# A change to a kernel

A Trainium2 kernel in Tile. Each change is traced through the code before it is run; then its result is given, and at the end why.

## The inputs

From the reference program:

~~~python
D_MODEL = 1024
BATCH = 1
SEQ = 2048
DEPTH = 1
GRID_W = 64
CTX_LEN = 256
D_MIX = D_MODEL
F_WIDTH = D_MIX // 4
N_FGROUPS = 4
FGROUP_DIM = F_WIDTH // N_FGROUPS
SSD_WIDTH = D_MIX - F_WIDTH
SSD_HEAD_DIM = 64
SSD_HEADS = SSD_WIDTH // SSD_HEAD_DIM
SSD_GROUPS = 4
HEADS_PER_GROUP = SSD_HEADS // SSD_GROUPS
D_STATE = 128
BC_WIDTH = SSD_GROUPS * D_STATE
CONV_DIM = SSD_WIDTH + 2 * BC_WIDTH
D_CONV = 7
CHUNK = 128
XBC_OFF = F_WIDTH + SSD_WIDTH
IN_WIDTH = XBC_OFF + CONV_DIM + 2 * SSD_HEADS
D_FF = -(-8 * D_MODEL // (3 * 256)) * 256
N_MOD = 6
EPS = 1e-6
kernel_name = 'fourier_ssd_hybrid_prefix_block'
_drawn_inputs = setup_inputs
def setup_inputs(seed: int = 0) -> dict:
    key = jax.random.key(seed)
    ks = jax.random.split(key, 24)
    nrm = lambda k, shape, fan_in: jax.random.normal(k, shape, jnp.float32) * fan_in ** -0.5
    gain = lambda k, n: 1.0 + 0.05 * jax.random.normal(k, (DEPTH, n), jnp.float32)
    dt0 = jnp.exp(jax.random.uniform(ks[10], (DEPTH, 2, SSD_HEADS), jnp.float32)
                  * (math.log(0.1) - math.log(0.001)) + math.log(0.001))
    return {
        'x': jax.random.normal(ks[0], (BATCH, SEQ, D_MODEL), jnp.float32),
        'c': jax.random.normal(ks[1], (BATCH, D_MODEL), jnp.float32),
        'ctx': jax.random.normal(ks[2], (BATCH, CTX_LEN, D_MODEL), jnp.float32),
        'c_ctx': jax.random.normal(ks[3], (D_MODEL,), jnp.float32),
        'w_ada': nrm(ks[4], (DEPTH, D_MODEL, N_MOD * D_MODEL), D_MODEL),
        'b_ada': 0.01 * jax.random.normal(ks[5], (DEPTH, N_MOD * D_MODEL), jnp.float32),
        'g_pre_mix': gain(ks[6], D_MODEL),
        'g_post_mix': gain(ks[7], D_MODEL),
        'g_pre_ffn': gain(ks[8], D_MODEL),
        'g_post_ffn': gain(ks[9], D_MODEL),
        'w_in': nrm(ks[11], (DEPTH, D_MODEL, IN_WIDTH), D_MODEL),
        'conv_w': nrm(ks[12], (DEPTH, CONV_DIM, D_CONV), D_CONV),
        'conv_b': 0.01 * jax.random.normal(ks[13], (DEPTH, CONV_DIM), jnp.float32),
        'dt_bias': dt0 + jnp.log(-jnp.expm1(-dt0)),
        'a_log': jnp.log(jax.random.uniform(ks[14], (DEPTH, 2, SSD_HEADS), jnp.float32, 1.0, 16.0)),
        'd_skip': 1.0 + 0.1 * jax.random.normal(ks[15], (DEPTH, SSD_HEADS), jnp.float32),
        'g_ssd': gain(ks[16], SSD_WIDTH),
        'w_out': nrm(ks[17], (DEPTH, D_MIX, D_MODEL), D_MIX),
        'w_gate': nrm(ks[18], (DEPTH, D_MODEL, D_FF), D_MODEL),
        'w_up': nrm(ks[19], (DEPTH, D_MODEL, D_FF), D_MODEL),
        'w_down': nrm(ks[20], (DEPTH, D_FF, D_MODEL), D_FF),
    }
def setup_inputs(seed=0):
    import zlib
    import numpy as np
    out = dict(_drawn_inputs(seed))
    spreads = {}
    factors = {'ctx': 5.439, 'c_ctx': 3.494, 'b_ada': 3.351, 'conv_b': 8.0, 'd_skip': 27.769}
    for name, (base, spread) in spreads.items():
        noise = np.random.default_rng([zlib.crc32(name.encode()), seed]).standard_normal(out[name].shape)
        drawn = base * np.exp(spread * noise) if base else spread * noise
        out[name] = __import__('jax').numpy.asarray(drawn.astype(out[name].dtype))
    for name, factor in factors.items():
        out[name] = (out[name] * factor).astype(out[name].dtype)
    return out
~~~

## The kernel

This version passes the check below. Parts that the changes do not touch are left out, as marked.

~~~python
import heapq
import math
from contextlib import ExitStack
from types import SimpleNamespace
import numpy as np
import concourse.bass as bass
import concourse.tile as tile
from concourse import mybir
from concourse._compat import with_exitstack
F32 = mybir.dt.float32
F32R = mybir.dt.float32r
BF16 = mybir.dt.bfloat16
I32 = mybir.dt.int32
AF = mybir.ActivationFunctionType
ALU = mybir.AluOpType
PSUM = bass.MemoryType.PSUM
DRAM = bass.MemoryType.DRAM
P = 128
D = 1024
KD = D // P
SEQ = 2048
CTX = 256
NCH = SEQ // P
HALF = 1024
# ... lines 25 to 27 left out
NH = 12
HD = 64
# ... lines 30 to 32 left out
DFF = 2816
NF = DFF // P
# ... lines 35 to 59 left out
class Pace:
    def __init__(self):
        self.now, self.t, self.busy, self.heap, self.count = 0.0, 0.0, {}, [], 0
        self.window, self.hurry, self.issued, self.forced = False, False, 0, 0
# ... lines 64 to 79 left out
    def step(self, chain):
        self.t = chain.t
        wait = next(chain.gen, self)
        chain.done = wait is self
        chain.t = self.t + (0.0 if chain.done else wait or 0.0)
        self.t = self.now
# ... lines 86 to 106 left out
class Paced:
    def __init__(self, engine, name, pace):
        self.engine, self.name, self.pace, self.table = engine, name, pace, None
    def __getattr__(self, op):
        issue = getattr(self.engine, op)
        def call(out, *args, **kw):
# ... lines 113 to 118 left out
            elif self.name == "ACT":
                cost = 0.19 + n * 0.00075
                table = args[1] if op == "activation" and args[1] in (AF.Silu, AF.Exp, AF.Sigmoid, AF.Ln) else None
                if table not in (None, self.table):
                    self.table, cost = table, cost + 1.3
            elif self.name == "DVE":
# ... lines 125 to 130 left out
@with_exitstack
def fourier_ssd_block(ctx, tc, a, dbg=None):
    nc = tc.nc
    pace = Pace()
    V, S, G, T = (Paced(e, n, pace) for e, n in
# ... lines 136 to 142 stand in the diff
    w_ada = a["w_ada"].rearrange("l d c -> (l d) c")
    w_out = a["w_out"].rearrange("l d c -> (l d) c")
    w_gate = a["w_gate"].rearrange("l (k p) c -> p (l k) c", p=P)
    w_up = a["w_up"].rearrange("l (k p) c -> p (l k) c", p=P)
# ... lines 147 to 159 stand in the diff
        return px.tile([P, 2, 512], F32, tag="y", name="y", bufs=1)
    def bank():
        return px.tile([P, 512], F32, tag="a", name="a")
    def act(slot, dt=F32R, shape=(P, KD, 512)):
        return ap.tile(list(shape), dt, tag=slot, name="act" + slot)
    def scratch(name, shape):
        return dp.tile(shape, F32, tag=name, name=name)
    def wload(src, shape):
        raw = wp.tile(shape, F32, tag="raw", name="raw", bufs=4)
        dma(raw, src)
        return raw
    def wparts(raw, shape, engine=V, first=None, pool=wp, tags=("hi", "lo")):
        hi = pool.tile(shape, F32R, tag=tags[0], name="hi")
        (first.tensor_copy if first else S.copy)(hi, raw)
        lo = pool.tile(shape, F32R, tag=tags[1], name="lo")
        engine.tensor_tensor(lo, raw, hi.bitcast(F32), op=ALU.subtract)
# ... lines 176 to 208 stand in the diff
        for _ in range(n):
            if next(gen, 0) == 0:
                return
    idle = iter(())
    ident = cp.tile([P, P], F32, name="ident")
# ... lines 214 to 220 left out
    def load_rows(pool, src, tags=("xt",) * 4):
        xt = []
        for t, rows in enumerate(src):
            xx = pool.tile([P, D], F32, tag=tags[t], name="xt", bufs=4 if tags[t] == "xt" else 2)
            dma(xx, rows)
            xt.append(xx)
        return xt
    def norm_steps(pool, xt, junk="v"):
        n = len(xt)
        ssq = pool.tile([P, 4], F32, tag="ssq", name="ssq")
        for t in range(n):
            jk = pool.tile([P, D], BF16, tag=junk, name="junk")
# ... lines 233 to 239 stand in the diff
            yield
    def modulate_steps(pool, xt, hi, lo, scol, shcol, psum, tags=("v",), share=False, ks=range(KD)):
        n = len(xt)
        w = n * P
        for k in ks:
            ps = psum()
            for t in range(n):
                T.transpose(ps[:, t * P : (t + 1) * P], xt[t][:, k * P : (k + 1) * P], ident)
            v = pool.tile([P, 512], F32, tag=tags[k % len(tags)], name="v")
            S.activation(v[:, 0:w], ps[:, 0:w], AF.Identity, bias=shcol[:, k : k + 1], scale=scol[:, k : k + 1])
            V.tensor_copy(hi[:, k, 0:w], v[:, 0:w])
            (G if share and k % 4 in (1, 2) else V).tensor_tensor(lo[:, k, 0:w], v[:, 0:w], hi[:, k, 0:w].bitcast(F32),
                                                        op=ALU.subtract)
            yield
    def section_rows(sec, i=0):
        base = 0 if sec == 2 else sec * HALF + i * 512
        src = ctx_d if sec == 2 else x_d
        return [src[base + t * P : base + (t + 1) * P, :] for t in range(2 if sec == 2 else 4)]
# ... lines 258 to 280 left out
    wa = [[act(t, F32, (P, 4, 2, 512)) for _ in range(2)] for t in "BC"]
    def ada_load(half, kb):
        src = w_ada[kb * P : (kb + 1) * P, 0 : 2 * D].rearrange("p (q h c) -> h p q c", q=2, h=2)
# ... lines 284 to 306 left out
    mods_d = [scratch(f"mod{i}", [1, D]) for i in range(4)]
# ... lines 308 to 311 left out
                wa = wp.tile([P, D], F32, tag="raw", name="adaw", bufs=4)
# ... lines 313 to 323 left out
            br = wp.tile([1, D], F32, tag="raw", name="br", bufs=4)
# ... lines 325 to 332 left out
                gr = wp.tile([1, D], F32, tag="raw", name="gr", bufs=4)
# ... lines 334 to 355 left out
        (hi, lo), (xh, xl, n) = w, acts
        for j, (wt, xx) in enumerate(((hi, xh), (hi, xl), (lo, xh))):
            T.matmul(ps[:, i, 0:n], wt[:, k, :], xx[:, k, 0:n], start=k == 0 and j == 0, stop=k == KD - 1 and j == 2)
    def project(w, acts, half=None, beside=None):
        ps = mm()
# ... lines 361 to 376 left out
        ps = pair()
        for i, (xh, xl, n) in enumerate(acts):
# ... lines 379 to 401 left out
        S.activation(u, u, AF.Sigmoid, scale=-1.0)
# ... lines 403 to 407 left out
        V.tensor_tensor(z, u, z, op=ALU.mult)
        yield
        V.tensor_tensor(u, z, z, op=ALU.mult)
# ... lines 411 to 422 left out
        V.tensor_tensor(v3(da), v3(dt), b24(aneg), op=ALU.mult)
        yield
        ps = bank()
# ... lines 426 to 457 left out
        acc = g_.tile([P, n], F32, tag="acc" if long else "sc", name="acc")
# ... lines 459 to 477 left out
        st = g_.tile([P, HALF], F32, tag="tok", name="tok")[:, 0:n]
# ... lines 479 to 489 left out
        res = []
# ... lines 491 to 524 left out
        for hh in range(2):
# ... lines 526 to 545 left out
        xt = g_.tile([P, NH * HD], F32, tag="l_x", name="l_x")
# ... lines 547 to 564 left out
        c0, end = 8 * sec, min(NCH - 1, 8 * sec + 8)
# ... lines 566 to 597 left out
    def fourier_steps():
        tt = act("B", F32, (P, 4, 4, 256))
        wk = act("B", F32, (P, 4, 4, 256))
        for fb in range(2):
# ... lines 602 to 605 left out
            for j in range(4):
# ... lines 607 to 615 left out
                for ps_ in ((1, 2), (3,)) if j else ():
                    turned = []
                    for i, p in enumerate(ps_):
                        th = -2 * math.pi * j * p / 16
                        xx, tm, tn = tt[:, p, j, :], wk[:, 3, 2 * i, :], wk[:, 3, 2 * i + 1, :]
# ... lines 621 to 628 left out
            fo = wk[:, 0:2].rearrange("p a b c -> p (a b c)")
            fov = fo.rearrange("p (l q r) -> p r q l", q=4, r=4)
            for p in range(4):
                kf = g_.tile([P, 4, 2, P], F32, tag="xt", name="kf", bufs=4)
                dma(kf, a["k_f"][:, p])
                gg = g_.tile([P, 4, 256], F32, tag="xt", name="gg", bufs=4)
# ... lines 635 to 647 left out
    blocks = group("z", 0)[:4] + [("dt", 0, 2)]
# ... lines 649 to 652 left out
    blocks += x_[:5] + [("dt", 0, 0)] + x_[5:] + group("C", 0)
    u_, b_, x_, z_ = group("u", 1), group("B", 1), group("x", 1), group("z", 1)
    cl = group("C", 1)
    blocks += u_ + [("dt", 0, 1)] + b_ + x_
    blocks += [cl[0], z_[0], cl[1], z_[1], cl[2], cl[3]] + z_[2:]
    def modulated(sec, xt, slot, *how):
        s = 1 if sec == 2 else 0
        hi, lo = act(slot), act(slot)
        return (hi, lo, len(xt) * P), modulate_steps(g_, xt, hi, lo, scc[:, s, :], shc[:, s, :], *how)
    wraw, wq = {}, {}
    def want(bi):
        if bi < len(blocks) and blocks[bi][0] != "dt":
            kind, j, sec = blocks[bi]
            c0 = off[kind] + j * P
            wraw[bi] = wload(w_in[:, :, c0 : c0 + P], [P, KD, P])
    def split(bi, *engines, **where):
# ... lines 669 to 692 stand in the diff
    mcol = cp.tile([P, 16], F32, name="mcol")
    wo_hi, wo_lo, hs = [], [], {}
    ordered = {mybir.EngineType.PE, mybir.EngineType.DVE, mybir.EngineType.Activation, mybir.EngineType.Pool}
    def chunk_loads(c, fourier=True):
        ch = SimpleNamespace(c=c)
        s, i = divmod(c, 8)
        cs = slice(i * P, (i + 1) * P)
        ch.xt, ch.bt = load_tok(c)
        ch.hf = g_.tile([P, NH * HD], F32, tag="lh", name="l_h", bufs=1)
        dma(ch.hf, hin_d[c])
        ch.bT = g_.tile([P, BB, P], F32, tag="v", name="l_bT")
        dma(ch.bT, bT_d[s].rearrange("g n q -> n g q")[:, :, cs])
        ch.cT = g_.tile([P, CB, P], F32, tag="l_cT", name="l_cT")
        dma(ch.cT, cT_d[s].rearrange("g n q -> n g q")[:, :, cs])
        off = g_.tile([P, D], F32, tag="u", name="off")
        ch.off = off[:, 0 : NH * HD]
        ch.fch = off[:, NH * HD :].rearrange("p (j q) -> p j q", j=2)
# ... lines 710 to 715 left out
    def gate_load(ch):
        s, i = divmod(ch.c, 8)
        src = szT_d[s].rearrange("j f q -> f j q")[:, :, i * P : (i + 1) * P]
        ch.sz = g_.tile([P, ZB, P], F32, tag="tok", name="l_sz")
# ... lines 720 to 727 left out
        ch.ab = []
        for g in range(NG):
            ab = g_.tile([P, 2, HPG, P], F32, tag="xt", name="ab", bufs=4)
# ... lines 731 to 734 left out
        ch.yh = wp.tile([P, KD, P], F32R, tag="hi", name="yh")
        ch.yl = wp.tile([P, KD, P], F32R, tag="lo", name="yl")
# ... lines 737 to 739 left out
        ch.h = hs["b"]
# ... lines 741 to 745 left out
        ps = bank()
# ... lines 747 to 749 left out
        ch.sc = g_.tile([P, NG, P], F32, tag="sc", name="sc")
        S.copy(ch.sc.rearrange("p g q -> p (g q)"), ps)
        ch.dg = g_.tile([P, NG, P], F32, tag="v", name="dg")
        G.tensor_tensor(ch.dg, ch.sc, ident.unsqueeze(1).to_broadcast([P, NG, P]), op=ALU.mult)
    def state_terms(ch):
        ch.offb = g_.tile([P, NH * HD], F32, tag="adacc", name="offb", bufs=1)
# ... lines 756 to 760 left out
        for hh in range(2):
# ... lines 762 to 766 left out
        ps = pair()
        for hh in range(2):
# ... lines 769 to 786 left out
        V.reduce_sum(ds, ch.dg, axis=mybir.AxisListType.X)
# ... lines 788 to 790 left out
        V.tensor_tensor(dq, dq, dsk, op=ALU.add)
        yield
        G.tensor_tensor(ch.off, ch.off, ch.offb, op=ALU.add)
        G.tensor_tensor(heads(ch.offb), heads(ch.xt), hb(dq), op=ALU.mult)
        G.tensor_tensor(ch.off, ch.off, ch.offb, op=ALU.add)
# ... lines 796 to 821 left out
        ch.yT = pair().rearrange("p a b -> p (a b)")
# ... lines 823 to 829 left out
        ch.yg = g_.tile([P, ZB, P], F32, tag="acc", name="yg")
# ... lines 831 to 833 left out
    def gate_split(ch):
        V.tensor_tensor(ch.yl[:, 2:, :], ch.yg, ch.yh[:, 2:, :].bitcast(F32), op=ALU.subtract)
        ch.sq = ch.off.rearrange("p (j q) -> p j q", j=ZB)
        S.activation(ch.sq, ch.yg, AF.Square)
    def square_sums(ch):
        sq = ch.sq
        V.tensor_tensor(sq[:, 0:3], sq[:, 0:3], sq[:, 3:6], op=ALU.add)
        V.tensor_tensor(sq[:, 0], sq[:, 0], sq[:, 1], op=ALU.add)
        V.tensor_tensor(sq[:, 0], sq[:, 0], sq[:, 2], op=ALU.add)
    def out_mm(ps, ch, ks, n):
        for k in ks:
            for j, (a_, w_) in enumerate(((ch.yh, wo_hi[n]), (ch.yl, wo_hi[n]), (ch.yh, wo_lo[n]))):
                T.matmul(ps[:, n, :], a_[:, k, :], w_[:, k, :], start=k == ks[0] and j == 0,
                         stop=k == ks[-1] and j == 2)
    def fourier_mm(ch):
        ch.pf = mm()
        for n in range(2):
            out_mm(ch.pf, ch, (0, 1), n)
# ... lines 852 to 921 stand in the diff
        state_prep(ch)
        yield 2.0
        steps(scores(ch))
        yield
# ... lines 926 to 928 left out
    def chunk_step(c, ch, nx, pv, ppv):
# ... lines 930 to 932 left out
        if nx:
            decay_loads(nx)
            gate_load(nx)
        r2 = mix_out(pv) if pv else idle
# ... lines 937 to 943 stand in the diff
            w, st, sk = weights(nx), state_terms(nx), skip_terms(nx)
        steps(r2, 2)
        gate(ch)
        steps(score)
        if ppv:
# ... lines 949 to 978 stand in the diff
        for _ in range(6):
# ... lines 980 to 997 stand in the diff
        dma(raw, w_out[2 * kp * P : 2 * (kp + 1) * P, n * 512 : (n + 1) * 512].rearrange("(k p) c -> p k c", p=P))
        return raw
    def load_wo(n, slot):
        wo_hi.append(act(slot))
        wo_lo.append(act(slot))
        for kp in range(KD // 2):
            raw = wo_raw.pop(0) if n else wo_load(n, kp)
            for kk in range(2):
                k = 2 * kp + kk
                g = ones[:, 0:1] if k < 2 else gssd[:, k - 2 : k - 1]
                S.activation(wo_hi[n][:, k, :], raw[:, kk, :], AF.Copy, scale=g)
                V.scalar_tensor_tensor(wo_lo[n][:, k, :], raw[:, kk, :], g, wo_hi[n][:, k, :].bitcast(F32),
                                       ALU.mult, ALU.subtract)
                yield
        if n == 0:
            wo_raw.extend(wo_load(1, kp) for kp in range(KD // 2))
# ... lines 1014 to 1017 left out
    def post_mix_rows():
        hs["gmix"] = g_.tile([P, D], F32, tag="dtp", name="gmix", bufs=1)
# ... lines 1020 to 1037 left out
    first = range(4)
    with tc.manual_schedule(engines=ordered):
# ... lines 1040 to 1108 left out
        turn = [0]
# ... lines 1110 to 1147 left out
        chains, splits, scan, prep1, begun = {}, {}, {}, {}, {}
# ... lines 1149 to 1188 left out
        while bi < nblk:
            kind, j, sec = blocks[bi]
            if kind == "dt":
                pace.drain(*[chains[b] for b in chains if blocks[b][0] == "dt"])
# ... lines 1193 to 1206 left out
            if bi == first1:
                b1 = after(bi, 1)
                want(after(bi, 3))
                pz = [mm(), mm()]
                pace.drain(splits[b1])
# ... lines 1212 to 1222 left out
            if bi == plain[-3]:
                pace.window = None
                pace.drain(ada)
                pace.drain(*[chains[b] for b in chains if blocks[b][0] != "z"], scan[1])
# ... lines 1227 to 1232 left out
            if bi == plain[-1]:
# ... lines 1234 to 1236 left out
                wo1 = load_wo(1, "C")
            if after(bi, 1) == first1:
                ps = project(wq.pop(bi), acts[sec], lambda: begun.update({1: True}))
            elif bi == plain[-1]:
                ps = project(wq.pop(bi), acts[sec], beside=wo1)
            else:
                ps = project(wq.pop(bi), acts[sec])
            finish_block(bi, ps)
            if kind == "x" and j == XB - 1:
                scan[sec] = pace.start(when(lambda sec=sec: settled("xB", sec), scan_steps(sec)), 8.0)
            bi += 1
        fourier_split(pend[0])
        pace.window = None
# ... lines 1250 to 1364 stand in the diff
                ws = [next_w() for _ in range(2 if end and fp == NF // 2 - 2 else 1)]
                order_ft = [(2 * fp + ff, t) for ff in range(2 * len(ws)) for t in range(4)]
                if fp + len(ws) == NF // 2:
# ... lines 1368 to 1394 stand in the diff
    import concourse.bacc as _bacc
    from concourse.bass_utils import run_bass_kernel_spmd as _run
    nc = _bacc.Bacc("TRN2", target_bir_lowering=False, num_devices=1, dynamic_dma_scratch_size=1024)
    arrays, args = {}, {}
    consts = shape_constants()
    for name in _INS + list(consts):
        arr = np.ascontiguousarray(consts[name] if name in consts else inputs[name])
        arrays[f"in_{name}_dram"] = arr
        args[name] = nc.dram_tensor(f"in_{name}_dram", arr.shape, mybir.dt.from_np(arr.dtype), kind="ExternalInput").ap()
    args["out"] = nc.dram_tensor("out_0_dram", (1, SEQ, D), F32, kind="ExternalOutput").ap()
# ... lines 1405 to 1408 left out
~~~

## The check

Each version is built for the chip and then run in the instruction-level simulator with its race detector on. The run must end, and the outputs must be finite and agree with the reference within bounds. A version can fail by a data race, a semaphore race, a deadlock, NaN or inf, wrong values, a read of memory that it has not written, or a refusal by the build. The simulator fills memory that was never written with NaN and refuses most reads of bytes that still belong to an earlier tile. Tile gives a tile its slot at its first write; tiles of one tag take their slots in the order in which the code first writes them, while other ready work may be reordered; a deadlock over slots is found when the kernel is built.

## Change 1, to the kernel above

~~~diff
--- before.py
+++ after.py
@@ -136,7 +136,6 @@
                   ((nc.vector, "DVE"), (nc.scalar, "ACT"), (nc.gpsimd, "POOL"), (nc.tensor, "PE")))
     dma = nc.sync.dma_start
     put = nc.scalar.dma_start
-    stop_after = (dbg or {}).get("stop")
     x_d = a["x"].rearrange("b t d -> (b t) d")
     ctx_d = a["ctx"].rearrange("b t d -> (b t) d")
     w_in = a["w_in"].rearrange("l (k p) c -> p (l k) c", p=P)
@@ -147,13 +146,15 @@
     w_down = a["w_down"].rearrange("l d c -> (l d) c")
     out_d = a["out"].rearrange("b t d -> (b t) d")
     cp = ctx.enter_context(tc.tile_pool(name="cp", bufs=1))
+    sm = ctx.enter_context(tc.tile_pool(name="sm", bufs=1))
     dp = ctx.enter_context(tc.tile_pool(name="dp", bufs=1, space=DRAM))
     pm = ctx.enter_context(tc.tile_pool(name="pm", bufs=2, space=PSUM))
     ap = ctx.enter_context(tc.tile_pool(name="ap", bufs=2))
     wp = ctx.enter_context(tc.tile_pool(name="wp", bufs=2))
     gs = ExitStack()
     g_ = gs.enter_context(tc.tile_pool(name="g", bufs=2))
-    px = gs.enter_context(tc.tile_pool(name="px", bufs=2, space=PSUM))
+    pxs = ExitStack()
+    px = pxs.enter_context(tc.tile_pool(name="px", bufs=2, space=PSUM))
     def mm():
         return pm.tile([P, 2, 512], F32, tag="mm", name="mm")
     def pair():
@@ -176,33 +177,33 @@
         return hi, lo
     def wsplit(src, shape):
         return wparts(wload(src, shape), shape)
-    def rsqrt_steps(pool, ssq, n, scale, out):
-        ms = pool.tile([P, n], F32, tag="rq_ms", name="rq_ms", bufs=3)
+    def rsqrt_steps(ssq, n, scale, out):
+        ms = sm.tile([P, n], F32, tag="rq_ms", name="rq_ms", bufs=3)
         V.tensor_scalar(ms, ssq, scale, EPS, ALU.mult, ALU.add)
         yield
-        ih = pool.tile([P, n], I32, tag="rq_ih", name="rq_ih", bufs=3)
+        ih = sm.tile([P, n], I32, tag="rq_ih", name="rq_ih", bufs=3)
         V.tensor_scalar(ih, ms.bitcast(I32), 1, None, ALU.logical_shift_right)
         yield
-        yi = pool.tile([P, n], I32, tag="rq_yi", name="rq_yi", bufs=3)
+        yi = sm.tile([P, n], I32, tag="rq_yi", name="rq_yi", bufs=3)
         V.tensor_scalar(yi, ih, -1, 0x5F3759DF, ALU.mult, ALU.add)
         yield
         V.tensor_scalar(ms, ms, -0.5, None, ALU.mult)
         yield
         y = yi.bitcast(F32)
         for it in range(3):
-            t = pool.tile([P, n], F32, tag="rq_t", name="rq_t", bufs=3)
+            t = sm.tile([P, n], F32, tag="rq_t", name="rq_t", bufs=3)
             V.tensor_tensor(t, y, y, op=ALU.mult)
             yield
             V.tensor_tensor(t, t, ms, op=ALU.mult)
             yield
-            yn = pool.tile([P, n], F32, tag="rq_y", name="rq_y", bufs=7)
+            yn = sm.tile([P, n], F32, tag="rq_y", name="rq_y", bufs=7)
             V.scalar_tensor_tensor(yn, t, 1.5, y, ALU.add, ALU.mult)
             y = yn
             yield
         out.append(y)
-    def rsqrt_cols(pool, ssq, n, scale):
+    def rsqrt_cols(ssq, n, scale):
         out = []
-        for _ in rsqrt_steps(pool, ssq, n, scale, out):
+        for _ in rsqrt_steps(ssq, n, scale, out):
             pass
         return out[0]
     def steps(gen, n=99):
@@ -233,7 +234,7 @@
             S.activation(jk, xt[t], AF.Square, accum_out=ssq[:, t : t + 1])
             yield
         rs = []
-        for _ in rsqrt_steps(pool, ssq[:, 0:n], n, 1.0 / D, rs):
+        for _ in rsqrt_steps(ssq[:, 0:n], n, 1.0 / D, rs):
             yield
         for t in range(n):
             V.tensor_scalar(xt[t], xt[t], rs[0][:, t : t + 1], None, ALU.mult)
@@ -669,24 +670,69 @@
         if bi in wraw:
             wq[bi] = wparts(wraw.pop(bi), [P, KD, P], *engines, **where)
         yield
-    order = [3, 2, 1, 0]
-    def up_src(i, f):
-        return (w_gate, w_up)[i][:, :, f * P : (f + 1) * P], [P, KD, P]
-    def down_src(n, fp):
-        src = w_down[2 * fp * P : 2 * (fp + 1) * P, n * 512 : (n + 1) * 512]
-        return src.rearrange("(f p) c -> p f c", p=P), [P, 2, 512]
-    stream = []
-    for _ in order:
-        stream += [up_src(i, f) for f in range(NF) for i in range(2)]
-        stream += [down_src(n, fp) for n in range(2) for fp in range(NF // 2)]
-    ready = {}
-    pos = [0]
+    PAIRS = ((3, 2), (1, 0))
+    NJ = NF // 2
+    GATE_UP = (w_gate, w_up)
+    def sequence(p, j):
+        if p == 0 and j == 0:
+            return [(m, i) for i in (0, 4) for m in range(2)] + [(m, i) for m in range(2) for i in (1, 2, 3, 5, 6)]
+        return [(m, i) for m in range(2) for i in range(7)]
+    stream = [("a", p, j, m, i) for p in range(2) for j in range(NJ) for m, i in sequence(p, j)]
+    stream += [("d", b, n, fp, None) for b in range(4) for n in range(2) for fp in range(NF // 2)]
+    quads, sums, ready = {}, {}, {}
+    pos = [0, 0]
+    def quad_load(j, m, h):
+        if (j, m, h) not in quads and j < 2 * NJ:
+            c = 256 * (j % NJ)
+            quads[j, m, h] = wload(GATE_UP[m][:, 4 * h : 4 * h + 4, c : c + 256], [P, 4, 256])
+    def quad(j, m, r, h):
+        quad_load(j, m, h)
+        return quads[j, m, h][:, :, r * P : (r + 1) * P]
+    def weight_block(j, m, i):
+        a11, a21 = (quad(j, m, r, 0) for r in range(2))
+        key = j, m
+        if i == 0:
+            return a11
+        if i in (1, 3) and key not in sums:
+            s1, s2 = (ta[0].tile([P, 4, P], F32, tag="ws", name="ws", bufs=3) for _ in range(2))
+            G.tensor_tensor(s1, a21, quad(j, m, 1, 1), op=ALU.add)
+            G.tensor_tensor(s2, s1, a11, op=ALU.subtract)
+            sums[key] = s1, s2
+        if i in (1, 3):
+            return sums[key][i == 1]
+        if i in (4, 5):
+            return quad(j, m, i - 4, 1)
+        s = ta[0].tile([P, 4, P], F32, tag="ws", name="ws", bufs=3)
+        if i == 2:
+            G.tensor_tensor(s, a11, a21, op=ALU.subtract)
+        else:
+            G.tensor_tensor(s, quad(j, m, 0, 1), sums.pop(key)[1], op=ALU.subtract)
+        return s
+    ta = []
+    def make(kind, p, j, m, i):
+        if kind == "d":
+            src = w_down[2 * m * P : 2 * (m + 1) * P, j * 512 : (j + 1) * 512]
+            return wsplit(src.rearrange("(f p) c -> p f c", p=P), [P, 2, 512])
+        j += NJ * p
+        src = weight_block(j, m, i)
+        w = wp.tile([P, 2, 4, P], F32R, tag=("hi", "lo")[pos[1] % 2], name="wa")
+        S.copy(w[:, 0], src)
+        V.tensor_tensor(w[:, 1], src, w[:, 0].bitcast(F32), op=ALU.subtract)
+        if i == 3:
+            jn, mn = (j, 1) if m == 0 else (j + 1, 0)
+            for h in range(2):
+                quad_load(jn, mn, h)
+        return w
+    def tiles_of(i):
+        return 1 if stream[i][0] == "a" else 2
     def fetch(n):
-        for i in range(pos[0], min(pos[0] + n, len(stream))):
-            if i not in ready:
-                ready[i] = wsplit(*stream[i])
+        while pos[1] < min(pos[0] + n, len(stream)):
+            if sum(tiles_of(i) for i in range(pos[0], pos[1] + 1)) > 4:
+                break
+            ready[pos[1]] = make(*stream[pos[1]])
+            pos[1] += 1
     def next_w():
-        fetch(2)
+        fetch(4)
         pos[0] += 1
         return ready.pop(pos[0] - 1)
     x2_d = [scratch(f"x2{c}", [P, D]) for c in range(NCH)]
@@ -852,70 +898,60 @@
     def fourier_out(ch):
         if ch.c > 0:
             ch.o = wp.tile([P, D], F32, tag="raw", name="o", bufs=4)
-        else:
-            ch.o = g_.tile([P, D], F32, tag="acc", name="o")
         S.copy(ch.o, ch.pf.rearrange("p a b -> p (a b)"))
     def group_norm(ch):
         ps = bank()
         T.matmul(ps[:, 0:1], ch.sq[:, 0], ones[:, 0:1], start=True, stop=True)
         ch.r1 = []
-        return rsqrt_steps(g_, ps[:, 0:1], 1, 1.0 / (NH * HD), ch.r1)
-    def mix_out(ch):
+        return rsqrt_steps(ps[:, 0:1], 1, 1.0 / (NH * HD), ch.r1)
+    def mix_out(ch, pool=g_, tag="v"):
         V.scalar_tensor_tensor(ch.o, ch.py.rearrange("p a b -> p (a b)"), ch.r1[0], ch.o, ALU.mult, ALU.add)
-        jk = g_.tile([P, D], BF16, tag="v", name="jk")
-        sq = g_.tile([P, 1], F32, tag="sq1", name="sq1")
+        jk = pool.tile([P, D], BF16, tag=tag, name="jk", bufs=2 if pool is g_ else 4)
+        sq = sm.tile([P, 1], F32, tag="sq1", name="sq1", bufs=2)
         S.activation(jk, ch.o, AF.Square, accum_out=sq)
         ch.r2 = []
-        return rsqrt_steps(g_, sq, 1, 1.0 / D, ch.r2)
+        return rsqrt_steps(sq, 1, 1.0 / D, ch.r2)
     def mix_scale(ch):
         V.scalar_tensor_tensor(ch.o, ch.o, ch.r2[0], hs["gmix"], ALU.mult, ALU.mult)
     def residual_load(ch):
         if ch.c > 1:
             ch.xr = wp.tile([P, D], F32, tag="raw", name="xr", bufs=4)
-        else:
-            ch.xr = g_.tile([P, D], F32, tag="u", name="xr")
         dma(ch.xr, x_d[ch.c * P : (ch.c + 1) * P, :])
     def residual(ch, engine):
         engine.tensor_tensor(ch.xr, ch.xr, ch.o, op=ALU.add)
         dma(x2_d[ch.c], ch.xr)
-    def tile_norm(t):
-        xn = g_.tile([P, D], F32, tag="acc", name="xn")
-        dma(xn, x2_d[NCH - 4 + t])
-        sq = g_.tile([P, 1], F32, tag="sq2", name="sq2")
-        jk = f_hi[:, :, t * P : (t + 1) * P]
+    def tile_norm(t, pair, xf, pool, tag, bufs):
+        r, q = divmod(t, 4)
+        xn = pool.tile([P, D], F32, tag=tag, name="xn", bufs=bufs)
+        dma(xn, x2_d[4 * pair[r] + 3 - q])
+        sq = sm.tile([P, 1], F32, tag="sq2", name="sq2", bufs=2)
+        jk = xf[r][:, :, (3 - q) * P : (4 - q) * P]
+        yield
         S.activation(jk, xn.rearrange("p (k q) -> p k q", k=KD), AF.Square, accum_out=sq)
-        yield
+        for _ in range(5):
+            yield
         rs = []
-        for _ in rsqrt_steps(g_, sq, 1, 1.0 / D, rs):
+        for _ in rsqrt_steps(sq, 1, 1.0 / D, rs):
             yield
         V.tensor_scalar(xn, xn, rs[0], None, ALU.mult)
-        prep["xn"] = xn
-    def tile_modulate(xn):
+        normed[t] = xn
+    def tile_modulate(t, xn, xf, psum):
+        r, q = divmod(t, 4)
+        out = xf[r][:, :, (3 - q) * P : (4 - q) * P]
         for kk in range(0, KD, 4):
-            ps = bank()
-            v = xn[:, kk * P : (kk + 4) * P].rearrange("p (k q) -> p k q", k=4)
+            ps = psum()
             for k in range(4):
                 T.transpose(ps[:, k * P : (k + 1) * P], xn[:, (kk + k) * P : (kk + k + 1) * P], ident)
             for k in range(4):
-                S.activation(v[:, k, :], ps[:, k * P : (k + 1) * P], AF.Identity,
+                S.activation(out[:, kk + k, :], ps[:, k * P : (k + 1) * P], AF.Identity,
                              bias=mcol[:, kk + k : kk + k + 1], scale=mcol[:, 8 + kk + k : 9 + kk + k])
-    def tile_split(xn, t):
-        v = xn.rearrange("p (k q) -> p k q", k=KD)
-        hi, lo = (f[:, :, t * P : (t + 1) * P] for f in (f_hi, f_lo))
-        V.tensor_copy(hi, v)
-        yield
-        G.tensor_tensor(lo, v, hi.bitcast(F32), op=ALU.subtract)
-        yield
-    def first_product(xs, res):
-        fetch(1)
-        ps = mm()
-        whi, wlo = ready[0]
-        for half in range(2):
-            for k in range(4 * half, 4 * half + 4):
-                for j, (wt, xx) in enumerate(((whi, xs[0]), (whi, xs[1]), (wlo, xs[0]))):
-                    T.matmul(ps[:, 0, :], wt[:, k, :], xx[:, k, :], start=k == 0 and j == 0, stop=k == KD - 1 and j == 2)
-            yield
-        res.append(ps)
+            yield
+    normed = {}
+    def norms():
+        for t in sorted(k for k in prep if k != "tn"):
+            steps(prep[t], 1)
+        steps(prep.get("tn", idle), 1)
+    TILE_AT = (13, 12, 10, 9, 7, 6, 4, 3)
     prep = {}
     last_sz = []
     def chunk_front(ch):
@@ -937,7 +973,6 @@
         if ppv:
             mix_scale(ppv)
         w = st = sk = score = idle
-        tn = prep.get("tn", idle)
         if nx:
             score = scores(nx)
             next(score)
@@ -949,30 +984,29 @@
             residual(ppv, G if nx else V)
         gate_split(ch)
         fourier_mm(ch)
-        if c == 0:
-            next(first)
         steps(w, 1)
-        fourier_out(ch)
+        if c > 0:
+            fourier_out(ch)
         steps(r2, 2)
         for i in range(4):
             steps(st, 1)
             if i == 1:
                 steps(sk, 1)
             steps(r2, 1)
-            steps(tn, 1)
+            norms()
         steps(sk)
         for _ in range(2):
             steps(w, 1)
             steps(st, 1)
-            steps(tn, 1)
+            norms()
         square_sums(ch)
-        sp = prep.pop("split", idle)
-        steps(sp, 1)
         ch.py = mm()
         out_mm(ch.py, ch, range(2, KD), 0)
-        if pv:
+        r1 = group_norm(ch)
+        if c == 0:
+            feed_forward(ch, pv)
+        elif pv:
             residual_load(pv)
-        r1 = group_norm(ch)
         steps(w, 1)
         steps(r2, 2)
         steps(w, 1)
@@ -980,18 +1014,22 @@
             steps(r1, 2)
             steps(w, 1)
             steps(r2, 1)
-            steps(tn, 1)
+            norms()
         steps(r1)
         steps(r2)
         if nx:
             fourier_split(nx)
-        steps(sp)
-        if c in (11, 8, 5, 2):
-            tile_modulate(prep["xn"])
-            prep["split"] = tile_split(prep.pop("xn"), (c - 2) // 3)
-        if c in (13, 10, 7, 4):
-            prep["tn"] = tile_norm((c - 4) // 3)
-            next(prep["tn"])
+        if c == 0:
+            mix_scale(pv)
+            residual(pv, G)
+        if c + 2 in TILE_AT:
+            t = TILE_AT.index(c + 2)
+            steps(prep.pop(t))
+            steps(tile_modulate(t, normed.pop(t), xf, bank))
+        if c in TILE_AT:
+            t = TILE_AT.index(c)
+            prep[t] = tile_norm(t, PAIRS[0], xf, *((wp, "raw", 4) if t % 2 else (g_, "acc", 2)))
+            next(prep[t])
         out_mm(ch.py, ch, range(2, KD), 1)
     def wo_load(n, kp):
         raw = wp.tile([P, 2, 512], F32, tag="raw", name="wo", bufs=4)
@@ -1250,115 +1288,248 @@
         pace.drain(chains[plain[-1]], chains[plain[-2]])
         prep["tn"] = wo1
         post_mix_rows()
-        f_hi, f_lo = act("A"), act("A")
-        ps0 = []
-        first = first_product((f_hi, f_lo), ps0)
+        xf = [act("A", F32) for _ in range(2)]
         ch, pv, ppv = pend[0], None, None
         gate_load(ch)
         nx = chunk_loads(NCH - 2)
+        pools, ff = [], SimpleNamespace()
+        def feed_forward(ch, pv):
+            gs.close()
+            ff.p3 = ctx.enter_context(tc.tile_pool(name="p3", bufs=3, reuse_waits="tile"))
+            ta.append(tas.enter_context(tc.tile_pool(name="ta", bufs=2, reuse_waits="tile")))
+            ff.x = xs0 = Blocks(xf, ta[0], "sg")
+            xs0.place(0)
+            xs0.parts(0)
+            rows = ff.p3.tile([P, 4, D], F32, tag="q", name="rows")
+            hs["gmix"], pv.xr, ch.xr, ch.o = (rows[:, i] for i in range(4))
+            dma(hs["gmix"], mods_d[0].rearrange("a d -> (a d)").partition_broadcast(P))
+            residual_load(pv)
+            residual_load(ch)
+            fourier_out(ch)
+            fetch(2)
+            xs0.place(4)
+            xs0.parts(4, G)
+            for i in (3, 1, 2):
+                xs0.sum(i)
+        tas = ExitStack()
+        hgate_d = [[scratch(f"hg{p}{g}", [P, 4, 2, 512]) for g in range(6)] for p in range(2)]
+        turn = [0]
+        def slot():
+            tag = "qBCBqqC"[turn[0] % 7]
+            turn[0] += 1
+            if tag == "q":
+                return ff.p3.tile([P, 2, 4, 512], F32R, tag="q", name="slot")
+            return act(tag, F32R, (P, 2, 4, 512))
+        def mbank(tag="m"):
+            return ff.pac.tile([P, 512], F32, tag=tag, name="m" + tag, bufs=3 if tag == "m" else 1)
+        def parts_into(sl, src, engine=V):
+            S.copy(sl[:, 0], src)
+            engine.tensor_tensor(sl[:, 1], src, sl[:, 0].bitcast(F32), op=ALU.subtract)
+        class Blocks:
+            def __init__(self, xf, pool, tag):
+                self.xf, self.pool, self.tag, self.slots = xf, pool, tag, {}
+            def place(self, i):
+                self.slots[i] = slot()
+            def sum(self, i):
+                x1, x2 = self.xf
+                if i == 3:
+                    V.tensor_tensor(x1[:, 0:4], x2[:, 0:4], x1[:, 0:4], op=ALU.subtract)
+                elif i == 1:
+                    self.t2 = [self.pool.tile([P, 2, 512], F32, tag=self.tag, name="t2", bufs=3 if self.tag == "sg" else 2) for _ in range(2)]
+                    for h in range(2):
+                        V.tensor_tensor(self.t2[h], x2[:, 4 + 2 * h : 6 + 2 * h], x1[:, 2 * h : 2 * h + 2], op=ALU.subtract)
+                elif i == 2:
+                    V.tensor_tensor(x2[:, 0:4], x2[:, 4:8], x2[:, 0:4], op=ALU.subtract)
+                else:
+                    for h in range(2):
+                        x = x1[:, 4 + 2 * h : 6 + 2 * h]
+                        G.tensor_tensor(x, x, self.t2[h], op=ALU.subtract)
+            def parts(self, i, engine=V):
+                x1, x2 = self.xf
+                sl = self.slots[i]
+                if i == 1:
+                    for h in range(2):
+                        S.copy(sl[:, 0, 2 * h : 2 * h + 2], self.t2[h])
+                        engine.tensor_tensor(sl[:, 1, 2 * h : 2 * h + 2], self.t2[h], sl[:, 0, 2 * h : 2 * h + 2].bitcast(F32),
+                                             op=ALU.subtract)
+                else:
+                    src = {0: x1[:, 0:4], 2: x2[:, 0:4], 3: x1[:, 0:4], 4: x1[:, 4:8], 5: x1[:, 4:8], 6: x2[:, 4:8]}[i]
+                    parts_into(sl, src, engine)
+        def gate_up(p, blocks, step, last):
+            for j in range(NJ):
+                apart = p == 0 and j == 0
+                if apart:
+                    b1 = [mm()[:, 0, :], mbank("t")]
+                else:
+                    bb = mm()
+                    b1 = [bb[:, m, :] for m in range(2)]
+                sg = [ta[0].tile([P, 2, 512], F32, tag="sg", name="sg", bufs=3) for _ in range(2)] if not apart else None
+                st = [SimpleNamespace() for _ in range(2)]
+                for m, i in sequence(p, j):
+                    s = st[m]
+                    if i in (1, 2, 3):
+                        s.b = getattr(s, "b", {})
+                        s.b[i] = mbank()
+                    ps = b1[m] if i in (0, 4) else s.b[{5: 2, 6: 3}.get(i, i)]
+                    w, x = next_w(), blocks.slots[i]
+                    for k in range(4):
+                        for n, (wi, xi) in enumerate(((0, 0), (0, 1), (1, 0))):
+                            T.matmul(ps, w[:, wi, k, :], x[:, xi, k, :], start=i < 4 and k == 0 and n == 0,
+                                     stop=k == 3 and n == 2, skip_group_check=i > 3)
+                    if i > 0 and sg is None and i != 4:
+                        sg = [ta[0].tile([P, 2, 512], F32, tag="sg", name="sg", bufs=3) for _ in range(2)]
+                    if apart and m == 1 and i == 4:
+                        yield
+                        sg = [ta[0].tile([P, 2, 512], F32, tag="sg", name="sg", bufs=3) for _ in range(2)]
+                        S.activation(sg[0][:, 0], b1[0], AF.Silu)
+                    if i == 0:
+                        s.u2 = ta[0].tile([P, 512], F32, tag="u", name="u2", bufs=4)
+                        S.copy(s.u2, ps)
+                    elif i == 1:
+                        V.tensor_tensor(s.u2, s.u2, ps, op=ALU.add)
+                    elif i == 2:
+                        s.u3 = ta[0].tile([P, 512], F32, tag="u", name="u3", bufs=4)
+                        V.tensor_tensor(s.u3, s.u2, ps, op=ALU.add)
+                    else:
+                        part = {4: (0, 0), 6: (0, 1), 5: (1, 0), 3: (1, 1)}[i]
+                        out = sg[part[0]][:, part[1]] if sg else None
+                        if i == 4:
+                            if m == 0 and not apart:
+                                S.activation(out, ps, AF.Silu)
+                            elif m == 1 and not apart:
+                                V.tensor_tensor(out, out, ps, op=ALU.mult)
+                        else:
+                            u = s.u3 if i == 3 else s.u2
+                            if m == 0:
+                                V.tensor_tensor(out, u, ps, op=ALU.add)
+                                S.activation(out, out, AF.Silu)
+                            else:
+                                c = u if i != 5 else ta[0].tile([P, 512], F32, tag="u", name="c", bufs=4)
+                                V.tensor_tensor(c, u, ps, op=ALU.add)
+                                (G if i != 6 else V).tensor_tensor(out, out, c, op=ALU.mult)
+                    if apart and m == 1 and i == 1:
+                        V.tensor_tensor(sg[0][:, 0], sg[0][:, 0], b1[1], op=ALU.mult)
+                    if j == NJ - 1 and m == 1:
+                        last(i)
+                    step()
+                for r in range(2):
+                    f = 2 * j + r
+                    dma(hgate_d[p][f // 4][:, f % 4], sg[r])
         for c in range(NCH - 1, -1, -1):
             chunk_step(c, ch, nx, pv, ppv)
             if c == 1:
                 fetch(1)
             ppv, pv, ch, nx = pv, ch, nx, chunk_loads(c - 2) if c > 1 else None
-        steps(first)
-        fetch(2)
-        residual_load(pv)
-        r2 = mix_out(pv)
-        mix_scale(ppv)
-        residual(ppv, V)
+        pxs.close()
+        ff.pac = ctx.enter_context(tc.tile_pool(name="pac", bufs=1, space=PSUM, reuse_waits="tile"))
+        xs0 = ff.x
+        def prepare():
+            for t in range(8):
+                for _ in tile_norm(t, PAIRS[1], xf1, ta[0], "xt", 2):
+                    yield
+                yield
+                for _ in tile_modulate(t, normed.pop(t), xf1, lambda: mbank("t")):
+                    yield
+        pre = [idle]
+        def beside():
+            steps(pre[0], 2)
+        def last0(i):
+            if i == 0:
+                xs1.slots = {}
+                xs1.place(0)
+                xs1.parts(0)
+                xs1.sum(3)
+                xs1.sum(1)
+            else:
+                xs1.place(i)
+                if i in (2, 5):
+                    xs1.sum(i)
+                xs1.parts(i, G if i in (2, 4) else V)
+        h0 = []
+        def last1(i):
+            if i < 6:
+                load_h(3, i, h0)
+        def load_h(b, g, to):
+            sl = slot()
+            r = (3 - b) % 2
+            n = min(4, NF - 4 * g)
+            raw = act("A", F32, (P, 4, 512))
+            dma(raw[:, 0:n], hgate_d[(3 - b) // 2][g][:, 0:n, r, :])
+            S.copy(sl[:, 0, 0:n], raw[:, 0:n])
+            G.tensor_tensor(sl[:, 1, 0:n], raw[:, 0:n], sl[:, 0, 0:n].bitcast(F32), op=ALU.subtract)
+            to.append(sl)
+        run = gate_up(0, xs0, beside, last0)
+        next(run)
+        for i in (1, 2, 3, 6):
+            xs0.place(i)
+        for i in (1, 2):
+            xs0.parts(i)
+        xs0.parts(3, G)
+        r2 = mix_out(pv, ta[0], "u")
+        steps(r2, 3)
+        xs0.sum(5)
+        xs0.parts(6)
         steps(r2)
         mix_scale(pv)
         residual(pv, V)
-    if stop_after == 2:
-        for c in range(NCH):
-            dma(a["x2"][c], x2_d[c])
-        gs.close()
-        return
-    def ffn_prep(pool, b, psum):
-        xt = load_rows(pool, [x2_d[4 * b + t] for t in range(4)])
-        steps(norm_steps(pool, xt))
-        hi, lo = act("A"), act("A")
-        steps(modulate_steps(pool, xt, hi, lo, mcol[:, 8:16], mcol[:, 0:8], psum))
-        return hi, lo
-    cur = f_hi, f_lo
-    gs.close()
-    p3s = ExitStack()
-    p3 = p3s.enter_context(tc.tile_pool(name="p3", bufs=2, reuse_waits="tile"))
-    pac = p3s.enter_context(tc.tile_pool(name="pac", bufs=2, space=PSUM, reuse_waits="tile"))
-    def fmm(which):
-        return (pm if which == 0 else pac).tile([P, 2, 512], F32, tag="mm", name="fmm")
-    gffn = p3.tile([P, D], F32, name="gffn", bufs=1)
+        xs0.place(5)
+        xs0.parts(5)
+    xf1 = [act("A", F32) for _ in range(2)]
+    xs1 = Blocks(xf1, ta[0], "xt")
+    pre[0] = prepare()
+    steps(run)
+    steps(gate_up(1, xs1, lambda: None, last1))
+    tas.close()
+    tb = ctx.enter_context(tc.tile_pool(name="tb", bufs=2, reuse_waits="tile"))
+    gffn = tb.tile([P, D], F32, name="gffn", bufs=1)
     dma(gffn, mods_d[3].rearrange("a d -> (a d)").partition_broadcast(P))
     def finish(b, os_, sq):
-        ss = p3.tile([P, 4], F32, tag="fss", name="fss")
+        ss = tb.tile([P, 4], F32, tag="fss", name="fss", bufs=2)
         V.tensor_tensor(ss, sq[:, :, 0], sq[:, :, 1], op=ALU.add)
-        rs = rsqrt_cols(p3, ss, 4, 1.0 / D)
+        rs = rsqrt_cols(ss, 4, 1.0 / D)
         for t in range(4):
-            x2 = p3.tile([P, D], F32, tag="xt", name="fx", bufs=4)
+            x2 = tb.tile([P, D], F32, tag="fx", name="fx")
             dma(x2, x2_d[4 * b + t])
             V.scalar_tensor_tensor(os_[t], os_[t], rs[:, t : t + 1], gffn, ALU.mult, ALU.mult)
             V.tensor_tensor(os_[t], os_[t], x2, op=ALU.add)
             dma(out_d[(4 * b + t) * P : (4 * b + t + 1) * P, :], os_[t])
     def finish_last(b, os_, sq, acc):
         h0, h1 = slice(0, 512), slice(512, D)
-        x2s = []
+        x2s = slot().rearrange("p a b c -> p (a b c)").bitcast(F32).rearrange("p (t d) -> p t d", t=4)
         for t in range(4):
-            x2 = p3.tile([P, D], F32, tag="xt", name="fx", bufs=4)
-            dma(x2, x2_d[4 * b + t])
-            x2s.append(x2)
+            dma(x2s[:, t], x2_d[4 * b + t])
             V.tensor_tensor(os_[t][:, h0], os_[t][:, h0], gffn[:, h0], op=ALU.mult)
         for t in range(4):
-            jk = p3.tile([P, 512], BF16, tag="fjk", name="fjk")
-            sq1 = p3.tile([P, 1], F32, tag="fsq1", name="fsq1", bufs=4)
+            jk = tb.tile([P, 512], BF16, tag="fjk", name="fjk")
+            sq1 = tb.tile([P, 1], F32, tag="fsq1", name="fsq1", bufs=4)
             S.activation(jk, acc[t], AF.Square, accum_out=sq1)
-            ss = p3.tile([P, 1], F32, tag="fss1", name="fss1", bufs=4)
+            ss = tb.tile([P, 1], F32, tag="fss1", name="fss1", bufs=4)
             V.tensor_tensor(ss, sq[t], sq1, op=ALU.add)
             rq = []
-            run = rsqrt_steps(p3, ss, 1, 1.0 / D, rq)
+            run = rsqrt_steps(ss, 1, 1.0 / D, rq)
             steps(run, 1)
             V.tensor_tensor(os_[t][:, h1], acc[t], gffn[:, h1], op=ALU.mult)
             steps(run)
             rows = out_d[(4 * b + t) * P : (4 * b + t + 1) * P, :]
             for hs_ in (slice(0, D),) if t < 2 else (h0, h1):
-                o, x2 = os_[t][:, hs_], x2s[t][:, hs_]
+                o, x2 = os_[t][:, hs_], x2s[:, t, hs_]
                 if t < 2 or (t == 2 and hs_ == h0):
                     S.activation(o, o, AF.Copy, scale=rq[0])
                     G.tensor_tensor(o, o, x2, op=ALU.add)
                 else:
                     V.scalar_tensor_tensor(o, o, rq[0], x2, ALU.mult, ALU.add)
                 dma(rows[:, hs_], o)
-    def ffn(b, xh, xl, gu, nxt, prev, last, begun=None):
-        hh = [act("B"), act("B"), act("C")]
-        hl = [act("C")] + [p3.tile([P, KD, 512], F32R, tag="actx", name="actx") for _ in range(2)]
-        for f in range(NF):
-            ps = begun or fmm(gu)
-            for i in range(2):
-                whi, wlo = next_w()
-                if begun:
-                    begun = None
-                    continue
-                for k in range(KD):
-                    for j, (wt, xx) in enumerate(((whi, xh), (whi, xl), (wlo, xh))):
-                        T.matmul(ps[:, i, :], wt[:, k, :], xx[:, k, :], start=k == 0 and j == 0, stop=k == KD - 1 and j == 2)
-            sg = p3.tile([P, 512], F32, tag="sg", name="sg")
-            S.activation(sg, ps[:, 0, :], AF.Silu)
-            V.tensor_tensor(sg, ps[:, 1, :], sg, op=ALU.mult)
-            th, tl_ = hh[f // 8][:, f % 8, :], hl[f // 8][:, f % 8, :]
-            S.copy(th, sg)
-            V.tensor_tensor(tl_, sg, th.bitcast(F32), op=ALU.subtract)
-            if f == 2 and prev is not None:
-                prev()
-        os_ = [p3.tile([P, D], F32, tag="fo", name="fo", bufs=4) for _ in range(4)]
-        sq = p3.tile([P, 4, 2], F32, tag="fsq", name="fsq")
-        res = None
+    def down(b, hsl, prev):
+        last = b == 0
+        nxt = []
+        os_ = [tb.tile([P, D], F32, tag="fo", name="fo", bufs=4) for _ in range(4)] if prev is None else None
+        sq = tb.tile([P, 4, 2], F32, tag="fsq", name="fsq", bufs=2)
         for n in range(2):
-            which = gu if n else 1 - gu
             end = n == 1 and last
-            if end:
-                acc = [fmm(w)[:, 0, :] for w in (which, which, 1 - which, 1 - which)]
+            if n:
+                acc = [mbank(t) for t in "mmmt"]
             else:
-                acc = [a_[:, i, :] for a_ in (fmm(which), fmm(which)) for i in range(2)]
+                acc = [a_[:, i, :] for a_ in (mm(), mm()) for i in range(2)]
             for fp in range(NF // 2):
                 if end and fp == NF // 2 - 1:
                     continue
@@ -1368,27 +1539,26 @@
                     order_ft.sort(key=lambda ft: ft[1])
                 for f, t in order_ft:
                     whi, wlo = ws[f // 2 - fp]
-                    for j, (hx, wt) in enumerate(((hh, whi), (hl, whi), (hh, wlo))):
-                        T.matmul(acc[t], hx[f // 8][:, f % 8, t * P : (t + 1) * P], wt[:, f % 2, :],
-                                 start=f == 0 and j == 0, stop=f == NF - 1 and j == 2)
+                    hx = hsl[f // 4][:, :, f % 4, t * P : (t + 1) * P]
+                    for j, (hi_, wt) in enumerate(((0, whi), (1, whi), (0, wlo))):
+                        T.matmul(acc[t], hx[:, hi_], wt[:, f % 2, :], start=f == 0 and j == 0, stop=f == NF - 1 and j == 2)
+                if n == 0 and fp == 2 and prev is not None:
+                    prev()
+                    os_ = [tb.tile([P, D], F32, tag="fo", name="fo", bufs=4) for _ in range(4)]
+                if not last and ((n == 0 and fp == 6) or (n == 1 and fp % 2 and fp < 10)):
+                    load_h(b - 1, len(nxt), nxt)
             if end:
                 finish_last(b, os_, [sq[:, t, 0:1] for t in range(4)], acc)
                 return None, None
-            fetch(2)
             for t in range(4):
                 ot = os_[t][:, n * 512 : (n + 1) * 512]
                 V.tensor_copy(ot, acc[t])
-                jk = p3.tile([P, 512], BF16, tag="fjk", name="fjk")
+                jk = tb.tile([P, 512], BF16, tag="fjk", name="fjk")
                 S.activation(jk, ot, AF.Square, accum_out=sq[:, t, n : n + 1])
-            if n == 0:
-                res = nxt()
-        return res, lambda: finish(b, os_, sq)
-    gu, prev = 0, None
-    for n, b in enumerate(order):
-        nxt = (lambda: ffn_prep(p3, order[n + 1], lambda: fmm(1 - gu)[:, 0, :])) if n < 3 else (lambda: None)
-        cur, prev = ffn(b, *cur, gu, nxt, prev, n == 3, ps0.pop() if n == 0 else None)
-        gu = 1 - gu
-    p3s.close()
+        return nxt, lambda: finish(b, os_, sq)
+    prev, hsl = None, h0
+    for b in (3, 2, 1, 0):
+        hsl, prev = down(b, hsl, prev)
 _INS = ["x", "c", "ctx", "c_ctx", "w_ada", "b_ada", "g_pre_mix", "g_post_mix", "g_pre_ffn", "g_post_ffn", "w_in",
         "conv_w", "conv_b", "dt_bias", "a_log", "d_skip", "g_ssd", "w_out", "w_gate", "w_up", "w_down"]
 def kernel(**inputs):
~~~

### Trace

1. The diff, hunk by hunk.
- `stop_after` goes, and its use goes with it.
- A new SBUF pool `sm` is added. `px` moves to its own stack `pxs`. `rsqrt_steps` takes its tiles from `sm`.
- The FFN weight stream becomes seven blocks per (j, m): raw tiles in `quads`, sums in tag "ws", results in one "hi" or "lo" tile.
- `mix_out`, `residual_load`, `fourier_out`, `tile_norm` and `tile_modulate` change pools and timing.
- `chunk_step` calls `feed_forward` at c == 0, which closes `g_` and opens `p3` (tag "q", bufs=3) and `ta`.
- `slot()`, `Blocks` and `gate_up` are new. Gated rows go to `hgate_d`, and `load_h` and `down` read them back.

2. Algebra of the seven products. Let A be the weight quads (output block r, K half h) and B the activations, with x1 and x2 as token halves.
- `s1` = A21+A22, `s2` = s1−A11, i=2 gives A11−A21, and i=6 gives A12−s2.
- `sum(3)` makes T1 = B12−B11, `sum(1)` makes T2 = B22−T1, and `sum(2)` makes T3 = B22−B12. `sum(5)` leaves B21−T2, the negated T4.
- i=4 accumulates on P1, giving C11.
- i=5 accumulates on b[2] and adds u2, giving C21.
- i=6 accumulates on b[3] and adds u2, giving C12.
- i=3 adds u3, giving C22.
- `sums[key][i == 1]` picks s2 for i=1 and s1 for i=3. These are the Winograd identities, so the values are right.

3. PSUM. `pm` has 2×2 banks. `px` had 2+2, and `pac` has 3+1 after `pxs.close()`, so both totals are 8. Each product has its own bank. Later products with start=False land in banks whose bits were set by their own group's start, and no other start touches that bank in between. The Trainium skill's PSUM page says such a matmul adds where the bit is set. This closes.

4. Raw ring, 4 slots. At the end of c=1 the live tiles are o(1), o(2) and xr(2). Tile t=7 was consumed by `tile_modulate` at c=1, so quad (0,0,0) is the fourth. At c=0 `residual(ppv…)` frees two, and quad (0,1,0) takes one. In `gate_up` the two h=1 quads follow after o(1) is gone. Later, `if i == 3` loads the next pair into slots whose readers (blocks 5 and 6 of the previous m) were emitted before. It fits.

5. hi/lo ring. `fetch(1)` at c=1 takes the slot of yh(1). `fetch(2)` at c=0 takes the slot of yl(1). Blocks alternate tags, and block i+4 takes the slot of block i after its matmuls. There are 308 "a" entries, an even number, and the limit of 4 tiles holds across the change to "d". The double `next_w()` at the end has no third entry left to fetch. Clean.

6. Ring "ws", 3 slots: s1, s2, S3, then the i=6 tile on S3, whose last read was i=2. The next s1 and s2 land on the slots of s1 and s2, read last by i=3 and i=6. Good.

7. Row order for `tile_norm`. t=0 at c=13 reads x2_d[15], written by residual of ppv=15 in that chunk. t=1 at c=12 reads 14. t=4 at c=7 reads 11. t=7 at c=3 reads 8, written at c=6. Every write comes earlier.

8. Tag "q" in `p3`, bufs=3. `turn` starts at 0 with string "qBCBqqC". Calls run in this order:
- `xs0.place(0)`: q
- `xs0.place(4)`: B
- `for i in (1, 2, 3, 6)`: C, B, q, q
- `xs0.place(5)`: C

So xs0 holds three q tiles: blocks 0, 3 and 6. `rows = ff.p3.tile([P, 4, D], F32, tag="q", ...)` is a fourth tile of the same tag. Does `rows` die before the fourth q is first written?

9. First writes in code order:
- `xs0.parts(0)` writes q number 1.
- The `hs["gmix"]` dma writes rows, number 2.
- `xs0.parts(3, G)` writes block 3, number 3.
- `xs0.parts(6)` writes block 6, number 4: `S.copy(sl[:, 0], src)`.

Which of the first three is released by then?
- Block 0 is read by matmuls at i=0 of every j up to 10. After `next(run)` only the j=0 ones were emitted, so it stays live.
- Block 3 has had no matmul at all.
- `rows` holds gmix, pv.xr, ch.xr and ch.o. After `parts(6)` come `steps(r2)`, `mix_scale(pv)` (reads gmix and o) and `residual(pv, V)` (reads xr, then the dma reads it).

No slot is free.

10. Can the later work run ahead? All of this lies inside `with tc.manual_schedule(engines=ordered)`, whose set includes DVE and Activation. The Vector queue receives `engine.tensor_tensor(sl[:, 1], src, sl[:, 0]...)` of parts(6) first, then the rest of r2, `mix_scale` and `residual`. The Vector subtraction needs the ACT copy, the copy needs the slot of `rows`, and that slot needs the Vector `residual` queued behind the subtraction. That is a cycle. The skill's PSUM page gives the ScalarE and VectorE queues as strict FIFO, so nothing at run time breaks it either. `reuse_waits="tile"` concerns tiles on the bytes of released pools, so it does not remove the wait.

11. Does an alternative tag save it? `slot()` passes no bufs, so 3 stands, and `turn` is used nowhere else before this point. The older `turn = [0]` is replaced by the new one before the first call of `slot()`. The count stays at four live tiles.

12. `gmix` is reloaded from `mods_d[0]`. The lines that built it before are left out, so its meaning is open. Order of x1 writes: `sum(3)` runs after `parts(0)`, and `sum(5)` after `parts(4, G)`, both tracked. SBUF: ap 96, wp 32, p3 48 and ta 34 KiB make 210 KiB plus `cp` and `sm`. `cp` is mostly unseen, so no total can be formed.

13. `xf1` is bound after the `with` block. `last0` and `prepare` first use it after that, because `pre[0]` is idle until then and `last` is called only at j=10. No fault there.

14. Weighing. The q-slot cycle of steps 8 to 10 is met on every schedule that keeps the Vector order, and it should appear when the kernel is built. A space refusal is possible but rests on unseen sizes. The forecast is a deadlock over the slots of tag "q", with `rows` as the tile that cannot be released.

Verdict before the run: it deadlocks (chance of passing: 10 in 100).

### Result

The version deadlocked.

~~~text
DeadlockException: Deadlock detected!
Tile xn_10482 (needed by I-10483, InstDMACopy from kernel.py::926) is waiting for a slot of tag 'xt' of pool 'ta' (bufs=2); all of that tag's slots are held by xn_10234, xn_9967.
Tile actA_9962 (needed by I-9970, InstActivation from kernel.py::113) is waiting for a slot of tag 'A' of pool 'ap' (bufs=2); all of that tag's slots are held by actA_5655, actA_5656.
Tile slot_9916 (needed by I-9937, InstTensorCopy from kernel.py::113) is waiting for a slot of tag 'q' of pool 'p3' (bufs=3); all of that tag's slots are held by rows_9760, slot_9757, slot_9915.
Tile wa_10105 (needed by I-10106, InstTensorCopy from kernel.py::113) is waiting for a slot of tag 'lo' of pool 'wp' (bufs=2); all of that tag's slots are held by wa_10056, wa_9972.
Tile ws_10171 (needed by I-10172, InstTensorTensor from kernel.py::113) is waiting for a slot of tag 'ws' (without tag= or offset=, a tile's tag is its name) of pool 'ta' (bufs=3); all of that tag's slots are held by ws_10103, ws_10146, ws_10147.
Tile mm_10125 (needed by I-10129, InstMatmult from kernel.py::113) is waiting for a slot of tag 'm' of pool 'pac' (bufs=3); all of that tag's slots are held by mm_10008, mm_10102, mm_9988.
Tile wa_10126 (needed by I-10127, InstTensorCopy from kernel.py::113) is waiting for a slot of tag 'hi' of pool 'wp' (bufs=2); all of that tag's slots are held by wa_10081, wa_9991.
Tile raw_10366 (needed by I-10367, InstDMACopy from kernel.py::170) is waiting for a slot of tag 'raw' (without tag= or offset=, a tile's tag is its name) of pool 'wp' (bufs=4); all of that tag's slots are held by raw_10059, raw_10061, raw_10216, raw_10218.
If the tiles on a line above must be live at the same time, raise bufs= for their tag or give some of them another tag.
  line 1575, in kernel: with tile.TileContext(nc) as tc:
~~~

## Trying a fix

Steps 8 to 10 found it. The line for tag 'q' (bufs=3) names `rows_9760` and two slots, blocks 0 and 3; `slot_9916`, block 6, waits at I-9937. Its copy must follow the last use of `rows`, so `xs0.parts(6)` belongs after `residual(pv, V)`, at no cost in space.

~~~diff
--- before.py
+++ after.py
@@ -1469,8 +1469,8 @@
         steps(r2, 3)
         xs0.sum(5)
-        xs0.parts(6)
         steps(r2)
         mix_scale(pv)
         residual(pv, V)
+        xs0.parts(6)
         xs0.place(5)
         xs0.parts(5)
~~~

The Vector work that ends the life of `rows` now stands ahead of both halves of `parts(6)`, and the block-6 matmuls are still emitted later, so the cycle opens. Block 5, in tag "C", still comes after it, and the tiles of tag "A" then go free. The later turns of "qBCBqqC" recount cleanly through `last0`, `last1`, `down` and `finish_last`. No space is added. A race or a wrong value that the deadlock hid remains possible. Chance of passing: 77 in 100.

The patched version passed the check.

The run confirms that `parts(6)` behind `residual(pv, V)` opens the cycle; the patched version was not run on a chip. The words "recount cleanly" are too strong for `last0`: its new blocks 1, 3 and 5 draw B, B and q, and wait for slots of the old blocks 2, 4 and 6, whose last matmuls the code emits later. That part lies outside `manual_schedule`, where other ready work may go ahead of the waiting copies. The patch cures the fault and keeps the whole change. It gives up splitting block 6 beside the rest of `r2`, which three slots never allowed. A fourth slot of tag "q" would not mend it: at 16 KiB per partition it takes the 210 KiB of step 12 to 226 KiB, above the 224 KiB of a partition.

## Why change 1 failed

The rule that decides is the message's own: a tile waits while all of its tag's slots are held. A slot's holder must therefore not have its last reader queued behind the first write that needs the slot, or behind work that depends on that write, wherever the order is fixed, as it is here by `manual_schedule`.

Before the change there was no tag "q". Chunk 0's `o` and `xr` lay in tags "acc" and "u" of `g_` and gmix in "dtp", so none of them shared slots with the operands of the FFN products.

On a chip. The build stops while the instructions are being ordered, so no program exists and nothing reaches a chip.

The trace in hindsight. The forecast was right, and steps 8 to 10 decided it.

Step 3 is false in "Each product has its own bank": per m, seven products use four banks, since 4 shares with 0, 5 with 2 and 6 with 3, as step 2 itself says.

Step 11's "`turn` is used nowhere else before this point" rests partly on left-out lines, but the observed holders agree with a start at 0. Step 12 left the space total open. The failing run ended while slots were being ordered; the patched version passed the build with the same pools and `bufs`.

To carry over. When a temporary tile shares a tag with long-lived operand tiles under a fixed issue order, list that tag's first writes and check that the temporary's last reader is issued before the write that needs its slot.
